# PSUM bank assignment and PE order for the last group's down-projection and the final RMS sum

A Trainium2 kernel in raw Bass, reviewed for correctness before it was run.

## The reference

~~~python
import math
import jax
import jax.numpy as jnp
from jax import lax
import numpy as np
D_MODEL = 2048
BATCH = 1
SEQ = 512
DEPTH = 1
HEAD_DIM = 128
DN_HEADS = 6
DIL_HEADS = 4
NSA_HEADS = 6
DN_WIDTH = DN_HEADS * HEAD_DIM
DIL_WIDTH = DIL_HEADS * HEAD_DIM
NSA_WIDTH = NSA_HEADS * HEAD_DIM
MIX_WIDTH = DN_WIDTH + DIL_WIDTH + NSA_WIDTH
DN_CONV = 4
DN_CHUNK = 64
DT_MIN = 1e-3
DT_MAX = 1e-1
DIL_PATTERNS = ((128, 1), (512, 4), (2048, 16))
NSA_KV_GROUPS = 2
NSA_Q_PER_KV = NSA_HEADS // NSA_KV_GROUPS
CMP_LEN = 32
CMP_STRIDE = 16
CMP_HIDDEN = 256
SLC_BLOCK = 64
SLC_TOPK = 16
SLC_LOCAL = 2
SLC_Q_BLOCK = 32
WIN = 512
NSA_KV_COLS = 3 * 2 * NSA_KV_GROUPS * HEAD_DIM
NSA_GATE_COLS = 3 * NSA_HEADS
IN_COLS = 3 * DN_WIDTH + DN_WIDTH + 2 * DN_HEADS + 3 * DIL_WIDTH + NSA_WIDTH + NSA_KV_COLS + NSA_GATE_COLS
REL_BUCKETS = 32
REL_MAX_DIST = 2048
N_BIAS_HEADS = DIL_HEADS + NSA_HEADS
D_FF = 5632
FFN_CONV = 3
Q_BLOCK = 128
EPS = 1e-6
NEG = -1e30
kernel_name = 'hybrid_deltanet_dilated_nsa_convffn'
def rmsnorm(x, g):
    xf = x.astype(jnp.float32)
    y = xf * lax.rsqrt(jnp.mean(xf * xf, axis=-1, keepdims=True) + EPS)
    return (y * g.astype(jnp.float32)).astype(x.dtype)
def l2norm(x):
    return x * lax.rsqrt(jnp.sum(x * x, axis=-1, keepdims=True) + EPS)
def causal_dwconv(x, w):
    k_w, c = w.shape
    return lax.conv_general_dilated(x, w[:, None, :].astype(x.dtype), window_strides=(1,),
                                    padding=[(k_w - 1, 0)], dimension_numbers=('NWC', 'WIO', 'NWC'),
                                    feature_group_count=c)
def rel_bucket(dist):
    max_exact = REL_BUCKETS // 2
    n = jnp.maximum(dist, 0)
    nf = jnp.maximum(n, 1).astype(jnp.float32)
    large = max_exact + (jnp.log(nf / max_exact) / math.log(REL_MAX_DIST / max_exact)
                         * (REL_BUCKETS - max_exact)).astype(jnp.int32)
    large = jnp.minimum(large, REL_BUCKETS - 1)
    return jnp.where(n < max_exact, n, large)
def masked_softmax(logits, mask):
    logits = jnp.where(mask, logits.astype(jnp.float32), NEG)
    m = jnp.max(logits, axis=-1, keepdims=True)
    p = jnp.exp(logits - m) * mask
    return p / jnp.maximum(jnp.sum(p, axis=-1, keepdims=True), 1e-30)
def split_cols(proj):
    sizes = (3 * DN_WIDTH, DN_WIDTH, DN_HEADS, DN_HEADS, 3 * DIL_WIDTH, NSA_WIDTH, NSA_KV_COLS, NSA_GATE_COLS)
    points = []
    acc = 0
    for s in sizes[:-1]:
        acc += s
        points.append(acc)
    return jnp.split(proj, points, axis=-1)
def chunk_gated_delta_rule(q, k, v, beta, g):
    B, H, S, dk = q.shape
    dv = v.shape[-1]
    C = DN_CHUNK
    N = S // C
    def to_chunks(t):
        return t.reshape((B, H, N, C) + t.shape[3:])
    q, k, v, beta, g = (to_chunks(t) for t in (q, k, v, beta, g))
    g = jnp.cumsum(g, axis=-1)
    k_beta = k * beta[..., None]
    v_beta = v * beta[..., None]
    causal = jnp.tril(jnp.ones((C, C), dtype=bool))
    decay = jnp.exp(jnp.where(causal, g[..., :, None] - g[..., None, :], -jnp.inf))
    eye = jnp.eye(C, dtype=q.dtype)
    a_mat = jnp.einsum('bhnid,bhnjd->bhnij', k_beta, k) * decay * (1.0 - eye)
    t_mat = lax.linalg.triangular_solve(eye + a_mat, jnp.broadcast_to(eye, a_mat.shape),
                                        left_side=True, lower=True, unit_diagonal=True)
    u = jnp.einsum('bhnij,bhnjd->bhnid', t_mat, v_beta)
    w = jnp.einsum('bhnij,bhnjd->bhnid', t_mat, k_beta * jnp.exp(g)[..., None])
    attn = jnp.einsum('bhnid,bhnjd->bhnij', q, k) * decay
    def step(state, xs):
        q_c, k_c, u_c, w_c, g_c, attn_c = xs
        v_new = u_c - jnp.einsum('bhck,bhkv->bhcv', w_c, state)
        o_c = (jnp.einsum('bhck,bhkv->bhcv', q_c * jnp.exp(g_c)[..., None], state)
               + jnp.einsum('bhij,bhjv->bhiv', attn_c, v_new))
        g_last = g_c[..., -1:]
        state = (state * jnp.exp(g_last)[..., None]
                 + jnp.einsum('bhck,bhcv->bhkv', k_c * jnp.exp(g_last - g_c)[..., None], v_new))
        return state, o_c
    xs = tuple(jnp.moveaxis(t, 2, 0) for t in (q, k, u, w, g, attn))
    state0 = jnp.zeros((B, H, dk, dv), q.dtype)
    _, o = lax.scan(step, state0, xs)
    return jnp.moveaxis(o, 0, 2).reshape(B, H, S, dv)
def gated_deltanet(qkv, z, b, a, conv_w, a_log, dt_bias, norm_g):
    B, S, _ = qkv.shape
    H, hd = DN_HEADS, HEAD_DIM
    f32 = jnp.float32
    qkv = jax.nn.silu(causal_dwconv(qkv, conv_w)).astype(f32)
    qkv = qkv.reshape(B, S, 3, H, hd).transpose(2, 0, 3, 1, 4)
    q = l2norm(qkv[0]) * hd ** -0.5
    k = l2norm(qkv[1])
    v = qkv[2]
    beta = jax.nn.sigmoid(b.astype(f32)).transpose(0, 2, 1)
    g = (-jnp.exp(a_log.astype(f32)) * jax.nn.softplus(a.astype(f32) + dt_bias.astype(f32))).transpose(0, 2, 1)
    o = chunk_gated_delta_rule(q, k, v, beta, g).transpose(0, 2, 1, 3)
    o = rmsnorm(o, norm_g) * jax.nn.silu(z.astype(f32).reshape(B, S, H, hd))
    return o.reshape(B, S, H * hd)
def dilated_attention(qkv, bias_tab):
    B, S, _ = qkv.shape
    H, hd = DIL_HEADS, HEAD_DIM
    f32 = jnp.float32
    qkv = qkv.astype(f32).reshape(B, S, 3, H, hd).transpose(2, 0, 3, 1, 4)
    q, k, v = qkv[0] * hd ** -0.5, qkv[1], qkv[2]
    tab = bias_tab.astype(f32)
    def block(bi):
        t = bi * Q_BLOCK + jnp.arange(Q_BLOCK)
        qb = lax.dynamic_slice_in_dim(q, bi * Q_BLOCK, Q_BLOCK, axis=2)
        outs, maxs, dens = [], [], []
        for window, dil in DIL_PATTERNS:
            j = jnp.arange(window // dil + 1)
            idx = t[:, None] - dil * j[None, :]
            valid = idx >= 0
            idx = jnp.maximum(idx, 0)
            kg = jnp.take(k, idx, axis=2)
            vg = jnp.take(v, idx, axis=2)
            logits = (jnp.einsum('bhqd,bhqjd->bhqj', qb, kg)
                      + tab[:, rel_bucket(dil * j)][None, :, None, :])
            logits = jnp.where(valid, logits, NEG)
            m = jnp.max(logits, axis=-1, keepdims=True)
            p = jnp.exp(logits - m) * valid
            den = jnp.sum(p, axis=-1, keepdims=True)
            outs.append(jnp.einsum('bhqj,bhqjd->bhqd', p, vg) / den)
            maxs.append(m)
            dens.append(den)
        m_all = maxs[0]
        for m_ in maxs[1:]:
            m_all = jnp.maximum(m_all, m_)
        wts = [d_ * jnp.exp(m_ - m_all) for d_, m_ in zip(dens, maxs)]
        num = wts[0] * outs[0]
        den_all = wts[0]
        for w_, o_ in zip(wts[1:], outs[1:]):
            num = num + w_ * o_
            den_all = den_all + w_
        return num / den_all
    o = lax.map(block, jnp.arange(S // Q_BLOCK))
    return o.transpose(1, 0, 3, 2, 4).reshape(B, S, H * hd)
def nsa_attention(q, kv, gate_logits, bias_tab, cmp_pos, cmp_w1, cmp_w2):
    B, S, _ = q.shape
    G, R, hd = NSA_KV_GROUPS, NSA_Q_PER_KV, HEAD_DIM
    f32 = jnp.float32
    qg = q.astype(f32).reshape(B, S, G, R, hd).transpose(0, 2, 3, 1, 4) * hd ** -0.5
    kv = kv.astype(f32).reshape(B, S, 3, 2, G, hd).transpose(2, 3, 0, 4, 1, 5)
    t = jnp.arange(S)
    tab = bias_tab.astype(f32)
    head_bias = tab.reshape(G, R, REL_BUCKETS)
    n_cmp = (S - CMP_LEN) // CMP_STRIDE + 1
    c_start = CMP_STRIDE * jnp.arange(n_cmp)
    blk_idx = c_start[:, None] + jnp.arange(CMP_LEN)[None, :]
    def compress(xs, i):
        blocks = jnp.take(xs, blk_idx, axis=2) + cmp_pos[i].astype(f32)
        hmid = jax.nn.gelu(jnp.einsum('bgcf,fh->bgch', blocks.reshape(B, G, n_cmp, CMP_LEN * hd),
                                      cmp_w1[i].astype(f32)))
        return jnp.einsum('bgch,hd->bgcd', hmid, cmp_w2[i].astype(f32))
    k_cmp = compress(kv[0, 0], 0)
    v_cmp = compress(kv[0, 1], 1)
    c_end = c_start + CMP_LEN - 1
    c_mask = c_end[None, :] <= t[:, None]
    c_bias = head_bias[:, :, rel_bucket(t[:, None] - c_end[None, :])]
    c_logits = jnp.einsum('bgrsd,bgcd->bgrsc', qg, k_cmp) + c_bias
    p_cmp = masked_softmax(c_logits, c_mask)
    o_cmp = jnp.einsum('bgrsc,bgcd->bgrsd', p_cmp, v_cmp)
    n_slc = S // SLC_BLOCK
    s_start = SLC_BLOCK * jnp.arange(n_slc)
    overlap = jnp.clip(jnp.minimum(c_start[:, None] + CMP_LEN, s_start[None, :] + SLC_BLOCK)
                       - jnp.maximum(c_start[:, None], s_start[None, :]), 0).astype(f32) / CMP_STRIDE
    imp = jnp.einsum('bgrsc,cj->bgsj', p_cmp, overlap)
    cur = t // SLC_BLOCK
    jb = jnp.arange(n_slc)
    forced = (jb[None, :] == 0) | ((jb[None, :] <= cur[:, None]) & (jb[None, :] > cur[:, None] - SLC_LOCAL))
    allowed = jb[None, :] <= cur[:, None]
    imp = jnp.where(forced, jnp.inf, jnp.where(allowed, imp, -jnp.inf))
    n_top = min(SLC_TOPK, n_slc)
    _, sel = lax.top_k(imp, n_top)
    sel_ok = sel <= cur[None, None, :, None]
    k_slc = kv[1, 0].reshape(B, G, n_slc, SLC_BLOCK, hd)
    v_slc = kv[1, 1].reshape(B, G, n_slc, SLC_BLOCK, hd)
    b_ix = jnp.arange(B)[:, None, None, None]
    g_ix = jnp.arange(G)[None, :, None, None]
    flat_bias = tab.reshape(-1)
    head_off = (jnp.arange(G)[:, None] * R + jnp.arange(R)[None, :])[None, :, :, None, None] * REL_BUCKETS
    in_blk = jnp.arange(SLC_BLOCK)
    def slc_step(bi):
        t0 = bi * SLC_Q_BLOCK
        tq = t0 + jnp.arange(SLC_Q_BLOCK)
        qb = lax.dynamic_slice_in_dim(qg, t0, SLC_Q_BLOCK, axis=3)
        sb = lax.dynamic_slice_in_dim(sel, t0, SLC_Q_BLOCK, axis=2)
        ok = lax.dynamic_slice_in_dim(sel_ok, t0, SLC_Q_BLOCK, axis=2)
        kg = k_slc[b_ix, g_ix, sb].reshape(B, G, SLC_Q_BLOCK, n_top * SLC_BLOCK, hd)
        vg = v_slc[b_ix, g_ix, sb].reshape(B, G, SLC_Q_BLOCK, n_top * SLC_BLOCK, hd)
        pos5 = sb[..., None] * SLC_BLOCK + in_blk
        mask5 = ok[..., None] & (pos5 <= tq[None, None, :, None, None])
        pos = pos5.reshape(B, G, SLC_Q_BLOCK, n_top * SLC_BLOCK)
        mask = mask5.reshape(B, G, SLC_Q_BLOCK, n_top * SLC_BLOCK)
        bias = flat_bias[head_off + rel_bucket(tq[None, None, :, None] - pos)[:, :, None]]
        logits = jnp.einsum('bgrqd,bgqkd->bgrqk', qb, kg) + bias
        p = masked_softmax(logits, mask[:, :, None])
        return jnp.einsum('bgrqk,bgqkd->bgrqd', p, vg)
    o_slc = lax.map(slc_step, jnp.arange(S // SLC_Q_BLOCK))
    o_slc = o_slc.transpose(1, 2, 3, 0, 4, 5).reshape(B, G, R, S, hd)
    k_win = jnp.pad(kv[2, 0], ((0, 0), (0, 0), (WIN, 0), (0, 0)))
    v_win = jnp.pad(kv[2, 1], ((0, 0), (0, 0), (WIN, 0), (0, 0)))
    span = Q_BLOCK + WIN
    rel = jnp.arange(Q_BLOCK)[:, None] + WIN - jnp.arange(span)[None, :]
    band = (rel >= 0) & (rel < WIN)
    w_bias = head_bias[:, :, rel_bucket(rel)]
    def win_step(bi):
        t0 = bi * Q_BLOCK
        qb = lax.dynamic_slice_in_dim(qg, t0, Q_BLOCK, axis=3)
        kb = lax.dynamic_slice_in_dim(k_win, t0, span, axis=2)
        vb = lax.dynamic_slice_in_dim(v_win, t0, span, axis=2)
        mask = band & ((t0 - WIN + jnp.arange(span)) >= 0)[None, :]
        logits = jnp.einsum('bgrqd,bgkd->bgrqk', qb, kb) + w_bias
        p = masked_softmax(logits, mask)
        return jnp.einsum('bgrqk,bgkd->bgrqd', p, vb)
    o_win = lax.map(win_step, jnp.arange(S // Q_BLOCK))
    o_win = o_win.transpose(1, 2, 3, 0, 4, 5).reshape(B, G, R, S, hd)
    gates = jax.nn.sigmoid(gate_logits.astype(f32)).reshape(B, S, G, R, 3).transpose(4, 0, 2, 3, 1)[..., None]
    o = gates[0] * o_cmp + gates[1] * o_slc + gates[2] * o_win
    return o.transpose(0, 3, 1, 2, 4).reshape(B, S, NSA_WIDTH)
def setup_inputs(seed: int = 0) -> dict:
    key = jax.random.key(seed)
    ks = jax.random.split(key, 17)
    f32 = jnp.float32
    L = DEPTH
    def nrm(k, shape, scale):
        return jax.random.normal(k, shape, f32) * scale
    dt = jnp.exp(jax.random.uniform(ks[5], (L, DN_HEADS), f32, minval=math.log(DT_MIN), maxval=math.log(DT_MAX)))
    return {
        'x': nrm(ks[0], (BATCH, SEQ, D_MODEL), 1.0),
        'norm1_g': 1.0 + nrm(ks[1], (L, D_MODEL), 0.02),
        'w_in': nrm(ks[2], (L, D_MODEL, IN_COLS), D_MODEL ** -0.5),
        'dn_conv': nrm(ks[3], (L, DN_CONV, 3 * DN_WIDTH), DN_CONV ** -0.5),
        'dn_a_log': jnp.log(jax.random.uniform(ks[4], (L, DN_HEADS), f32, minval=1.0, maxval=16.0)),
        'dn_dt_bias': dt + jnp.log(-jnp.expm1(-dt)),
        'dn_norm_g': 1.0 + nrm(ks[6], (L, HEAD_DIM), 0.02),
        'cmp_pos': nrm(ks[7], (L, 2, CMP_LEN, HEAD_DIM), 0.02),
        'cmp_w1': nrm(ks[8], (L, 2, CMP_LEN * HEAD_DIM, CMP_HIDDEN), (CMP_LEN * HEAD_DIM) ** -0.5),
        'cmp_w2': nrm(ks[9], (L, 2, CMP_HIDDEN, HEAD_DIM), CMP_HIDDEN ** -0.5),
        'w_out': nrm(ks[10], (L, MIX_WIDTH, D_MODEL), MIX_WIDTH ** -0.5),
        'norm2_g': 1.0 + nrm(ks[11], (L, D_MODEL), 0.02),
        'ffn_up': nrm(ks[12], (L, D_MODEL, 2 * D_FF), D_MODEL ** -0.5),
        'ffn_conv': nrm(ks[13], (L, FFN_CONV, 2 * D_FF), FFN_CONV ** -0.5),
        'ffn_down': nrm(ks[14], (L, D_FF, D_MODEL), D_FF ** -0.5),
        'rel_bias': nrm(ks[15], (N_BIAS_HEADS, REL_BUCKETS), 0.2),
        'final_g': 1.0 + nrm(ks[16], (D_MODEL,), 0.02),
    }
def reference(x, norm1_g, w_in, dn_conv, dn_a_log, dn_dt_bias, dn_norm_g, cmp_pos, cmp_w1, cmp_w2,
              w_out, norm2_g, ffn_up, ffn_conv, ffn_down, rel_bias, final_g):
    dil_bias = rel_bias[:DIL_HEADS]
    nsa_bias = rel_bias[DIL_HEADS:]
    for l in range(DEPTH):
        h = rmsnorm(x, norm1_g[l])
        proj = jnp.einsum('bsd,dp->bsp', h, w_in[l])
        dn_qkv, dn_z, dn_b, dn_a, dil_qkv, nsa_q, nsa_kv, nsa_g = split_cols(proj)
        o_dn = gated_deltanet(dn_qkv, dn_z, dn_b, dn_a, dn_conv[l], dn_a_log[l], dn_dt_bias[l], dn_norm_g[l])
        o_dil = dilated_attention(dil_qkv, dil_bias)
        o_nsa = nsa_attention(nsa_q, nsa_kv, nsa_g, nsa_bias, cmp_pos[l], cmp_w1[l], cmp_w2[l])
        mix = jnp.concatenate([o_dn, o_dil, o_nsa], axis=-1).astype(x.dtype)
        x = x + jnp.einsum('bsm,md->bsd', mix, w_out[l])
        h = rmsnorm(x, norm2_g[l])
        u = causal_dwconv(jnp.einsum('bsd,df->bsf', h, ffn_up[l]), ffn_conv[l])
        u_gate, u_val = jnp.split(u, 2, axis=-1)
        x = x + jnp.einsum('bsf,fd->bsd', jax.nn.silu(u_gate) * u_val, ffn_down[l])
    return rmsnorm(x, final_g)
_drawn_inputs = setup_inputs
def setup_inputs(seed=0):
    import zlib
    import numpy as np
    out = dict(_drawn_inputs(seed))
    spreads = {}
    factors = {'norm1_g': 4.112,
     'dn_norm_g': 7.334,
     'cmp_pos': 64.0,
     'norm2_g': 12.345,
     'final_g': 8.441,
     'rel_bias': 4.345}
    for name, (base, spread) in spreads.items():
        noise = np.random.default_rng([zlib.crc32(name.encode()), seed]).standard_normal(out[name].shape)
        drawn = base * np.exp(spread * noise) if base else spread * noise
        out[name] = jnp.asarray(drawn.astype(out[name].dtype))
    for name, factor in factors.items():
        out[name] = (out[name] * factor).astype(out[name].dtype)
    return out
~~~

## The kernel before

This version passed the check below.

Parts that the change does not touch are left out, as marked.

~~~python
import math
from contextlib import ExitStack, contextmanager
from itertools import islice
import numpy as np
import concourse.bass as bass
from concourse import mybir
F32 = mybir.dt.float32
F32R = mybir.dt.float32r
ALU = mybir.AluOpType
ACT = mybir.ActivationFunctionType
AX = mybir.AxisListType
P = 128
SEQ = 512
D_MODEL = 2048
HD = 128
TB = SEQ // P
KT = D_MODEL // P
DN_H, DIL_H, NSA_H, NSA_G = 6, 4, 6, 2
NSA_R = NSA_H // NSA_G
CHUNK = 128
N_CHUNK = SEQ // CHUNK
D_FF = 5632
FT = D_FF // P
GT = 4
N_GROUP = FT // GT
CMP_LEN, CMP_STRIDE, CMP_HID = 32, 16, 256
N_CMP = (SEQ - CMP_LEN) // CMP_STRIDE + 1
BUCKETS, REL_MAX = 32, 2048
EPS = 1e-6
SCALE = HD ** -0.5
BIG = 1e30
FILL_NORM, FILL_A, FILL_AT, FILL_Y, FILL_D, FILL_UW, FILL_C = 10, 2, 3, 2, 2, 3, 2
QW = 512
RING = 8
AHEAD = 4
TW_DIL, TW_NSA = 512, 896
YLEN = 1024
FFN_UNIT = 4 * DN_H + 3 * DIL_H + 6 * NSA_G + 2 * 4 + NSA_H + KT
C_G, C_BETA, C_GC, C_BG, C_KD = range(5)
WO_QUARTERS = ((0, 0), (1, 0), (0, 1), (1, 1), (0, 2), (1, 2), (2, 0), (2, 1), (2, 2), (0, 3), (1, 3), (2, 3))
LEVELS = (2, 4, 8, 16, 32, 64)
(K_ID, K_ONE, K_TRI, K_ML, K_MU, K_M1) = range(6)
K_LV = 6
N_CST = K_LV + len(LEVELS)
N_SMALL = 2 * DN_H + 3 * NSA_H
TICKS = {"dn_dve": 20, "dn_act": 4, "nsa_dve": 50, "dil_act": 10, "nsa_act": 6,
# ... lines 47 to 68 left out
def program(nc, t):
    with ExitStack() as ctx:
        def sem(name):
            return ctx.enter_context(nc.semaphore(name))
        def sb(c, name, shape, dt=F32):
            return c.enter_context(nc.sbuf_tensor(name, shape, dt))
# ... lines 75 to 84 left out
        bank = [ctx.enter_context(nc.psum_tensor(f"bank{i}", [P, QW], F32)) for i in range(8)]
        PB, W = bank[:4], bank[4:]
        ident, ones = cst[:, K_ID, :], cst[:, K_ONE, :]
        ob = [sb(ctx, f"head_out{g}", [P, SEQ]) for g in range(NSA_G)]
        mix_d = nc.dram_tensor("mix_scratch", (KT, P, SEQ), F32).ap()
        row_d = nc.dram_tensor("bias_row", (DIL_H + NSA_H, YLEN), F32)
        rows_d = nc.dram_tensor("bias_rows", (DIL_H + NSA_H, P, YLEN), F32)
# ... lines 92 to 194 left out
        X_PIECES = ((0, 1), (1, 4), (4, 8), (8, 12), (12, 16))
# ... lines 196 to 202 left out
        with ExitStack() as c1, nc.Block() as block:
# ... lines 204 to 209 left out
            THIRD_EARLY = 8
# ... lines 211 to 297 left out
        with ExitStack() as c2, nc.Block() as block:
            names = ("gb qp kp vp zs qT kT kbg kdec vb m1 D DT EG qg A AT T U Y attnT u wT vn sk osc cr").split()
            B = {n: sb(c2, f"dn_{n}", [P, SEQ]) for n in names}
            LT = sb(c2, "dn_LT", [P, len(LEVELS), SEQ])
            S = sb(c2, "dn_S", [P, P])
# ... lines 303 to 328 left out
            NL = len(LEVELS)
            QK_LEVEL = 4
            LO_LEVEL = (2, 2, 2, 2, 1, 1)
            EARLY = 14
# ... lines 333 to 410 left out
            def dn_pe(pe, h, next_units, first=False, last=False):
# ... lines 412 to 496 left out
                for c in range(N_CHUNK):
# ... lines 498 to 509 left out
                    nc.tensor.matmul(W[3][:, cc], B["attnT"][:, cc], B["vn"][:, cc],
                                     start=False, stop=True).then_inc(s_ps, 1)
                    fill(FILL_C - last)
                fill(1000)
                if last:
                    pe.wait_ge(osc_v, h + 1)
                    turn_out(pe, W[1])
            def turn_out(pe, dst):
                for b in range(TB):
                    m = nc.tensor.transpose(dst[:, b * P:(b + 1) * P], B["osc"][:, b * P:(b + 1) * P], ident)
# ... lines 520 to 555 left out
            def dn_act(act, h, splits, last):
# ... lines 557 to 588 left out
                for b in range(TB):
                    alink(act, nc.scalar.activation(trash[:], W[3][:, b * P:(b + 1) * P], ACT.Square,
                                                    accum_out=ssq[:, b:b + 1]))
                nc.scalar.activation(rms[:], ssq[:], ACT.Sqrt, bias=eps_t[:], scale=1.0 / HD).then_inc(o_a, 1)
                act.wait_ge(o_a, h + 1)
            def scale_q(dve, h, part):
                if part < 2:
                    half = slice(part * SEQ // 2, (part + 1) * SEQ // 2)
# ... lines 597 to 602 left out
            def head_out(dve, h, src):
# ... lines 604 to 608 left out
                dve.wait_ge(o_v, h + 2)
            def dn_dve(dve, h, splits, last, first=False):
                left = [min(splits, EARLY)]
                def sp_lo(n):
# ... lines 613 to 623 left out
                step(nc.vector.tensor_tensor(v3(B["D"][:]), v3(B["m1"][:]), c3b(K_ML), ALU.add))
                nc.vector.tensor_tensor(v3(B["DT"][:]), v3(B["m1"][:]), c3b(K_MU), ALU.add).then_inc(masks_v, 1)
                dve.wait_ge(tr_ps, 2 * h + 1)
                nc.vector.tensor_tensor(v3(B["vb"][:]), v3(W[3][:]), bc(hp[:, C_BETA, :], P), ALU.mult)\
# ... lines 628 to 640 left out
                def level_mask(lv):
                    dve.wait_ge(at_a, h + 1)
                    nc.vector.tensor_tensor(v3(LT[:, lv, :]), v3(B["AT"][:]), c3b(K_LV + lv), ALU.mult).then_inc(lt_v, 1)
                def turned_k(dst, scale):
                    dve.wait_ge(tr_ps, 2 * h + 2)
                    nc.vector.tensor_tensor(v3(B[dst][:]), v3(W[1][:]), bc(hp[:, scale, :], P), ALU.mult)\
# ... lines 647 to 676 left out
                for c in range(N_CHUNK):
# ... lines 678 to 684 left out
                    nc.vector.scalar_tensor_tensor(S[:], S[:], B["EG"][:, end:end + 1], W[2][:, 0:P],
                                                   ALU.mult, ALU.add).then_inc(s_v, 1)
                    for _ in range(4):
                        next(convs, None)
# ... lines 689 to 915 left out
        MIX_EARLY = [*range(DN_H + DIL_H)] + [DN_H + DIL_H + NSA_R * g + r for r in range(NSA_R - 1) for g in range(NSA_G)]
        MIX_LATE = [DN_H + DIL_H + NSA_R * g + NSA_R - 1 for g in range(NSA_G)]
        MIX_ORDER = MIX_EARLY + MIX_LATE
# ... lines 919 to 924 left out
        WO_FRONT = [(u, kt) for u, q in WO_QUARTERS for kt in range(4 * q, 4 * q + 4)]
# ... lines 926 to 938 left out
        with ExitStack() as c4, nc.Block() as block:
# ... lines 940 to 963 left out
            UNITS = 12
            BLOCKS_AT = (5, 8)
            V_UNITS = (5, 7, 9, 11)
            K_UNITS = tuple(u for u in range(UNITS) if u not in V_UNITS)
# ... lines 968 to 972 left out
            Q_CMP = Q4 + 4 * (UNITS - 3)
            Q_HEAD = Q_CMP + 2 * W1Q + 8
            STEPS = 4 * TB
            NSA_FILLS = (1, 2) * (STEPS // 2)
            WO_FILLS = (0,) * 5 + (1,) + (2,) * 10
            WO_EARLY = WO_FRONT[:24]
            MIX_AT = 2
            WO_SPLIT_AT = (8, 10, 12, 14)
# ... lines 981 to 987 left out
            def nsa_pe(pe, r, last):
# ... lines 989 to 995 left out
                n0 = N4 + 4 * r
                def group(i):
                    return i // 2, i % 2
                def step_scores(t):
# ... lines 1000 to 1017 left out
                for g in range(NSA_G):
                    pe.wait_ge(c_pt, 2 * r + g + 1)
                    nc.tensor.matmul(PB[2 + g][:], vc[:, g, :], PTc[:, g, :], start=True, stop=False).then_inc(c_o, 1)
                for t in range(STEPS):
                    i, b = t // TB, t % TB
# ... lines 1023 to 1181 left out
            def _(pe):
# ... lines 1183 to 1194 left out
                for i in range(2):
                    pe.wait_ge(cb_l, i + 1)
                    evicted(pe, UNITS - 2 + i)
                    for q in range(W1Q):
                        s = pe_q.n % RING
                        pe.wait_ge(lo_done, pe_q.at(1))
                        for ll in range(2):
                            l = 2 * q + ll
# ... lines 1203 to 1238 left out
            KV_DST = [lg[:, 0], lg[:, 2], lg[:, 1], lg[:, 3], kT[0][0][:], qs[0][:], kT[0][1][:], qs[1][:],
# ... lines 1240 to 1321 left out
        CG = D_MODEL // QW
        HALF = SEQ // 2
        FAR, FARQ = 4, 4 * FFN_UNIT
        STEPQ, N_STEP = 18, CG * (N_GROUP - 1)
# ... lines 1326 to 1342 left out
        PAIR_AT = (8, 0, 2, 4)
        H2A = GT
        def h2(d, part):
            a = PAIR_AT[d // 4]
            return y[:, a:a + 2, d % 4, part, :]
# ... lines 1348 to 1353 left out
        def far_hi(act, src):
            if act_q.n >= FARQ + FAR:
                act.wait_ge(q_used, act_q.at(1 - FAR))
            nc.scalar.activation(f_hi[:, act_q.n % FAR, :], src, ACT.Copy).then_inc(hi_done, 1)
            act_q.n += 1
        def far_lo(dve, src):
            dve.wait_ge(hi_done, dve_q.at(1))
            s = dve_q.n % FAR
            nc.vector.tensor_tensor(f_lo[:, s, :], src, f_hi[:, s, :].bitcast(F32), ALU.subtract).then_inc(lo_done, 1)
            dve_q.n += 1
        def unit_hi(act, n=1):
# ... lines 1365 to 1376 left out
        def square(act, d):
            act.wait_ge(ss_v, d + 1)
            nc.scalar.activation(sq[:], x1[:, d, :], ACT.Square).then_inc(sq_a, 1)
        def add_square(dve, d):
            dve.wait_ge(sq_a, d + 1)
            dve.wait_ge(ss_v, d + 1)
            nc.vector.tensor_tensor(ssq[:], ssq[:], sq[:], ALU.add).then_inc(ss_v, 1)
        def residual(dve, d):
            dve.wait_ge(q_used, Q5 + (4 * (d + 1) if d > 1 else 10 + d))
            nc.vector.tensor_tensor(x1[:, d, :], x1[:, d, :], PB[d % 4][:], ALU.add).then_inc(wo_free, 1)
            dve.wait_ge(wo_free, 4 + d + 1)
        with nc.Block() as block:
# ... lines 1389 to 1407 left out
            def _(act):
# ... lines 1409 to 1418 left out
                act.wait_ge(g2_in, 48)
                act.wait_ge(lo_done, FARQ)
                for d in range(H2A):
                    h2_high(act, d)
            @block.vector
            def _(dve):
# ... lines 1425 to 1427 left out
                dve.wait_ge(m_lo, KT)
                nc.vector.memset(ssq[:], 0.0).then_inc(ss_v, 1)
                for d in range(KT):
                    if d < KT - 2:
# ... lines 1432 to 1444 left out
        QS = Q7 + 8 * GT
        QF = QS + STEPQ * N_STEP
        class Step:
            def __init__(self, k):
                self.k = k
            def at(self, mult, off):
                return mult * self.k + off
            def group(self):
                return self.k // CG + 1
        def g_tile(group, j):
            return g[:, 6 if j == 3 else 3 * (group % 2) + j, :, :]
        def piece(ap, n):
            return ap[:, n * QW:(n + 1) * QW]
        SOURCES = (piece(BX11, 0), piece(BX11, 1), piece(BX12, 0), piece(BX12, 1), piece(BD, 0),
# ... lines 1459 to 1461 left out
        LAST = (piece(BX11, 0), piece(BX11, 1), piece(BX12, 0), piece(BX12, 1),
# ... lines 1463 to 1465 left out
        with ExitStack() as c7, nc.Block() as block:
# ... lines 1467 to 1477 left out
            SQ_SUMMED, SQ_SLOTS = KT - 4, 8
            OUT_PIECES = (*((d, d + 2) for d in range(0, KT - 2, 2)), (KT - 2, KT - 1), (KT - 1, KT))
# ... lines 1480 to 1483 left out
            def first_up_pe(pe):
                for u in range(2 * GT):
                    if u < 4:
                        pe.wait_ge(wo_free, 4 + KT - 4 + u + 1)
                    else:
                        pe.wait_ge(sc_v, u - 3)
                    for kt in range(KT):
                        s = pe_q.n % FAR
                        if u == 0:
                            pe.wait_ge(h2_v, kt + 1)
                        if kt % 4 == 0:
                            pe.wait_ge(lo_done, pe_q.at(1))
                        k = slice(kt % 4 * P, (kt % 4 + 1) * P)
                        for n, (w, part) in enumerate(((f_hi, 0), (f_lo, 0), (f_hi, 1))):
                            m = nc.tensor.matmul(pair3(PB[u % 4][:]), w[:, s, k], h2(kt, part),
                                                 start=(kt == 0 and n == 0), stop=(kt == KT - 1 and n == 2))
                        if kt % 4 == 3:
                            m.then_inc(q_used, 1)
                            pe_q.n += 1
                    if u == 0:
                        pe.wait_ge(ss_v, KT + 1)
                        nc.tensor.matmul(W[0][:], ones_f[:], ssq[:], start=True, stop=True).then_inc(rms_ps, 1)
            def product_pe(pe, bank, moving, wide, fresh, done):
                both, main = bank[:], bank[:, 0:HALF]
                for half in range(2):
                    s = pe_q.n % FAR
                    pe.wait_ge(lo_done, pe_q.at(1))
                    for kt in range(4):
                        w_h, w_l = (w[:, s, kt * P:(kt + 1) * P] for w in (f_hi, f_lo))
                        x = y[:, moving[half], kt]
                        new, last = fresh and half == 0 and kt == 0, done and half == 1 and kt == 3
                        if wide:
                            nc.tensor.matmul(both, w_h, x.rearrange("p h n -> p (h n)"),
                                             start=new, stop=last, skip_group_check=True)
                        else:
                            nc.tensor.matmul(main, w_h, x[:, 0, :], start=new, stop=False, skip_group_check=True)
                            nc.tensor.matmul(main, w_h, x[:, 1, :], start=False, stop=False, skip_group_check=True)
                        m = nc.tensor.matmul(main, w_l, x[:, 0, :], start=False, stop=last, skip_group_check=True)
                    m.then_inc(q_used, 1)
                    pe_q.n += 1
            def down_quarter_pe(pe, st, group, kt, ends=False):
                s = pe_q.n % FAR
                pe.wait_ge(lo_done, pe_q.at(1))
                if st.k % CG == 0:
                    pe.wait_ge(gl_v, st.at(1, kt + 1))
                x = g_tile(group, kt)
                for b in range(4):
                    if kt == 0:
                        pe.wait_ge(dn_free, st.at(4, b + 1))
                    for n, (w, part) in enumerate(((f_hi, 0), (f_lo, 0), (f_hi, 1))):
                        m = nc.tensor.matmul(W[b][:], w[:, s, b * P:(b + 1) * P], x[:, part, :],
                                             start=(kt == 0 and n == 0), stop=(kt == GT - 1 and n == 2))
                    if ends and kt == GT - 1 and b < 3:
                        m.then_inc(dn_ps, 1)
                m.then_inc(q_used, 1)
                pe_q.n += 1
            def step_pe(pe, st):
                A, Bk, C = PB[st.k % 2], PB[2], PB[3]
                down = st.k // CG
                pe.wait_ge(cp_a, st.at(5, 1))
                product_pe(pe, A, Y11, False, True, False)
                pe.wait_ge(c_v, st.at(3, 1))
                product_pe(pe, Bk, Y21, True, True, True)
                down_quarter_pe(pe, st, down, 0)
                pe.wait_ge(cp_a, st.at(5, 7))
                product_pe(pe, A, T2, True, False, False)
                pe.wait_ge(c_v, st.at(3, 2))
                product_pe(pe, C, T1, False, True, False)
                down_quarter_pe(pe, st, down, 1)
                pe.wait_ge(cp_a, st.at(5, 9))
                product_pe(pe, C, Y22, True, False, True)
                down_quarter_pe(pe, st, down, 2)
                pe.wait_ge(t_lo, 8)
                pe.wait_ge(cp_a, st.at(5, 8))
                product_pe(pe, A, T3, True, False, False)
                down_quarter_pe(pe, st, down, 3)
                pe.wait_ge(cp_a, st.at(5, 10))
                product_pe(pe, A, T4, True, False, True)
            def tap_of(group, v, k, j):
                n = (v * 3 + k) * GT + j
                return fwg[:, group % 2, n:n + 1]
            def tap(act, v, group, j):
                nc.scalar.activation((cg, cv)[v], us[v], ACT.Copy, scale=tap_of(group, v, 2, j)).then_inc(tap_a, 1)
            def step_hi(act, st, j):
                n = j % STEPQ
                late = STEPQ if j >= STEPQ else 0
                one = 16 * (2 if late else 1)
                two = 32 if late else 0
                if n == 0:
# ... lines 1573 to 1592 left out
            LAST_READY = {4: (in_x21, 1), 6: (in_x22, 1), 8: (in_da, 1), 9: (in_db, 1), 10: (in_x11, 2), 12: (in_x12, 2),
                          14: (in_x21, 2)}
            def last_hi(act, n):
                if n in LAST_READY:
                    signal, times = LAST_READY[n]
                    per_step = 2 if signal in (in_da, in_db) else 1
                    act.wait_ge(signal, IN0 + 16 * (per_step * N_STEP + times))
                far_hi(act, LAST[n])
            def halves(bank):
                return bank[:].rearrange("p (h n) -> p h n", h=2)
            def copy_out(act, dst, src):
                nc.scalar.activation(dst, src, ACT.Copy).then_inc(cp_a, 1)
            def step_act(act, st):
                A, C = PB[st.k % 2], PB[3]
# ... lines 1607 to 1623 left out
                act.wait_ge(q_used, q(9))
                act.wait_ge(c_v, st.at(3, 3))
                copy_out(act, p5[:], C[:, 0:HALF])
                act.wait_ge(prod_v, st.at(1, 4))
                nc.scalar.activation(g_tile(pup, pj)[:, 0, :], cg, ACT.Copy).then_inc(gh_a, 1)
                for n in (13, 14, 15, 16):
                    step_hi(act, st, n)
                if j == 0 and up > 1:
                    act.wait_ge(taps_in, 16 * (up - 1))
                act.wait_ge(sc_v, st.at(2, 9))
                act.wait_ge(gl_v, st.at(1, 4))
                tap(act, 0, up, j)
                step_hi(act, st, 17)
                step_hi(act, st, 18)
                act.wait_ge(q_used, q(15))
                act.wait_ge(c_v, st.at(3, 5))
                copy_out(act, UV1_LOW, halves(A))
                act.wait_ge(conv_v7, st.at(2, 9))
# ... lines 1642 to 1648 left out
            def scale_up(dve, v):
                nc.vector.tensor_tensor(us[v], us[v], r2[:], ALU.mult).then_inc(sc_v, 1)
            def conv_up(dve, v, done, group, j):
                dst, u = (cg, cv)[v], us[v]
                dve.wait_ge(sc_v, done)
# ... lines 1654 to 1656 left out
                nc.vector.scalar_tensor_tensor(dst[:, 2:SEQ], u[:, 0:SEQ - 2], tap_of(group, v, 0, j),
                                               dst[:, 2:SEQ], ALU.mult, ALU.add).then_inc(conv_v7, 1)
            def product_gate(dve, n):
                dve.wait_ge(silu7, n)
                dve.wait_ge(conv_v7, n + n)
                nc.vector.tensor_tensor(cg, cg, cv, ALU.mult).then_inc(prod_v, 1)
            def gate_lo(dve, n, group, j):
                dve.wait_ge(gh_a, n)
                dve.wait_ge(prod_v, n)
                x = g_tile(group, j)
                nc.vector.tensor_tensor(x[:, 1, :], cg, x[:, 0, :].bitcast(F32), ALU.subtract).then_inc(gl_v, 1)
            def down_add(dve, st, b):
                d = 4 * (st.k % CG) + b
                dve.wait_ge(q_used, st.at(STEPQ, QS + 16))
                dve.wait_ge(dn_free, st.at(4, 4 + b))
                nc.vector.tensor_tensor(x1[:, d, :], x1[:, d, :], W[b][:], ALU.add).then_inc(dn_free, 1)
            def first_sum(dve, st):
                dve.wait_ge(in_x21, st.at(16, IN0 + 16))
                dve.wait_ge(in_x22, st.at(16, IN0 + 16))
                nc.vector.tensor_tensor(BX21, BX21, BX22, ALU.add).then_inc(s_v, 1)
            def second_sum(dve, st):
                dve.wait_ge(s_v, st.at(4, 1))
                dve.wait_ge(in_x11, st.at(16, IN0 + 16))
                dve.wait_ge(lo_done, st.at(STEPQ, QS + 2))
                nc.vector.tensor_tensor(BX11, BX21, BX11, ALU.subtract).then_inc(s_v, 1)
            def fourth_sum(dve, st):
                dve.wait_ge(s_v, st.at(4, 2))
                dve.wait_ge(lo_done, st.at(STEPQ, QS + 4))
                nc.vector.tensor_tensor(BX12, BX12, BX11, ALU.subtract).then_inc(s_v, 1)
            def third_sum(dve, st):
                dve.wait_ge(lo_done, st.at(STEPQ, QS + 9))
                nc.vector.tensor_tensor(BX21, BX22, BX11, ALU.subtract).then_inc(s_v, 1)
            def added(dve, dst, src):
                link(dve, nc.vector.tensor_tensor(dst, dst, src, ALU.add))
            def corner(dve, dst, src):
                nc.vector.tensor_tensor(dst, dst, src, ALU.add).then_inc(c_v, 1)
            def step_dve(dve, st, nxt, before=True):
                up, j = st.k // CG + 1, st.k % CG
                pup, pj = (up, j - 1) if j else (up - 1, GT - 1)
                prev = Step(st.k - 1)
                def add(b):
                    if before:
                        down_add(dve, prev, b)
                add(1)
                step_lo(dve, 4)
                add(2)
                dve.wait_ge(cp_a, st.at(5, 6))
                dve.wait_ge(c_v, st.at(3, 3))
                if before:
                    added(dve, uv, low)
# ... lines 1707 to 1721 left out
                dve.wait_ge(q_used, st.at(STEPQ, QS + 4))
                dve.wait_ge(cp_a, st.at(5, 7))
                added(dve, ug[:, 0:HALF], PB[2][:, 0:HALF])
                corner(dve, ug[:, 0:HALF], PB[2][:, HALF:])
# ... lines 1726 to 1734 left out
                dve.wait_ge(q_used, st.at(STEPQ, QS + 12))
                dve.wait_ge(cp_a, st.at(5, 8))
                added(dve, ug[:, HALF:], low[:, HALF:])
                added(dve, ug[:, HALF:], PB[3][:, 0:HALF])
                corner(dve, ug[:, HALF:], PB[3][:, HALF:])
                dve.wait_ge(c_v, st.at(3, 5))
                scale_up(dve, 0)
                step_lo(dve, 16)
# ... lines 1743 to 1746 left out
                step_lo(dve, 18)
                dve.wait_ge(cp_a, st.at(5, 10))
                corner(dve, uv[:, HALF:], p5[:])
                step_lo(dve, 19)
# ... lines 1751 to 1761 left out
            T_ORDER = {T1: 0, T2: 1, T4: 2, T3: 3}
            def t_high(act, T, a, src):
                nc.scalar.activation(y[:, T[a], :, 0, :], src, ACT.Copy).then_inc(t_hi, 1)
            def t_low(dve, T, a, src):
                dve.wait_ge(t_hi, 2 * T_ORDER[T] + a + 1)
                nc.vector.tensor_tensor(y[:, T[a], :, 1, :], src, y[:, T[a], :, 0, :].bitcast(F32), ALU.subtract).then_inc(t_lo, 1)
            def t_raw(dve, d, col, dst, minus):
                nc.vector.scalar_tensor_tensor(dst, x1[:, d, col:col + HALF], g2[:, d:d + 1], minus, ALU.mult, ALU.subtract)\
                    .then_inc(h2_v, 1)
# ... lines 1771 to 1783 left out
            def _(sp):
                load_units(sp, FFN_UNIT + 2 * GT)
                src = t["ffn"]
                def load(dst, row, a, n, signal):
                    s = src[row, :, a * QW:(a + n) * QW] if isinstance(row, int) else \
                        src[bass.ds(row, 1), :, a * QW:(a + n) * QW].rearrange("u p n -> p (u n)")
                    sp.dma_start(dst, s).then_inc(signal, 16)
                load(piece(BD, 0), 0, 8, 1, in_da)
                load(piece(BD, 1), 0, 9, 1, in_db)
                sp.wait_ge(lo_done, QS - 4)
                load(BX11, 0, 0, 2, in_x11)
                load(BX12, 0, 2, 2, in_x12)
                sp.wait_ge(lo_done, QS)
                load(BX21, 0, 4, 2, in_x21)
                load(BX22, 0, 6, 2, in_x22)
                for s in range(N_STEP):
                    def split(n):
                        sp.wait_ge(lo_done, s * STEPQ + (QS + n))
                    split(5)
                    load(piece(BD, 0), s, 10, 1, in_da)
                    sp.wait_ge(s_v, s * 4 + 4)
                    load(BX11, s + 1, 0, 2, in_x11)
                    if s % CG == 1 and s // CG + 2 < N_GROUP:
                        group = s // CG + 2
                        sp.wait_ge(conv_v7, 8 * (group - 1))
                        sp.dma_start(fwg[:, group % 2, :], t["ffn_conv"][:, group, :]).then_inc(taps_in, 16)
                    split(10)
                    load(piece(BD, 1), s, 11, 1, in_db)
                    split(12)
                    load(BX12, s + 1, 2, 2, in_x12)
                    split(13)
                    load(piece(BD, 0), s + 1, 8, 1, in_da)
                    split(15)
                    load(BX21, s + 1, 4, 2, in_x21)
                    split(16)
                    load(piece(BD, 1), s + 1, 9, 1, in_db)
                    split(18)
                    load(BX22, s + 1, 6, 2, in_x22)
                sp.wait_ge(lo_done, QF + 2)
                load(BX11, N_STEP, 10, 2, in_x11)
                sp.wait_ge(lo_done, QF + 4)
                load(BX12, N_STEP + 1, 0, 2, in_x12)
                sp.wait_ge(lo_done, QF + 6)
                load(BX21, N_STEP + 1, 2, 2, in_x21)
                for a, e in OUT_PIECES:
                    sp.wait_ge(fin_v, e)
                    sp.dma_start(t["out"][:, a:e, :], x1[:, a:e, :]).then_inc(out_s, 16)
                sp.wait_ge(out_s, 16 * len(OUT_PIECES))
            @block.tensor
            def _(pe):
                first_up_pe(pe)
                pe.wait_ge(t_lo, 6)
                for k in range(N_STEP):
                    step_pe(pe, Step(k))
                for c in range(CG):
                    for kt in range(GT):
                        down_quarter_pe(pe, Step(N_STEP + c), N_GROUP - 1, kt, True)
                pe.wait_ge(ss_v, KT + 1 + SQ_SUMMED)
                nc.tensor.matmul(PB[0][:], ones_f[:], ssq[:], start=True, stop=False)
                for d in range(SQ_SUMMED, KT):
                    pe.wait_ge(sq_a, KT + d + 1)
                    m = nc.tensor.matmul(PB[0][:], ones_f[:], fin_square(d), start=False, stop=(d == KT - 1))
                m.then_inc(rms_ps, 1)
            def t1_first(act, k):
                nc.scalar.activation(t2f[:, k // 4, k % 4, 0, :], x1[:, k, 0:HALF], ACT.Copy, scale=g2[:, k:k + 1])\
                    .then_inc(h2_a, 1)
            def t3_first(act, k):
                nc.scalar.activation(t3f[:, k // 4, k % 4, :], x1[:, k, HALF:], ACT.Copy, scale=g2[:, k:k + 1])\
                    .then_inc(h2_a, 1)
            def between_act(act, j, half, n):
                if (j, half) == (0, 1):
                    t1_first(act, 2 * n)
                    t1_first(act, 2 * n + 1)
                elif (j, half) == (2, 0):
                    T = (T1, T2)[n // 2]
                    act.wait_ge(h2_v, KT + 24)
                    t_high(act, T, n % 2, (t1f, t2f)[n // 2][:, n % 2, :, 1, :])
                elif (j, half) == (2, 1):
                    if n < 2:
                        t_high(act, T4, n, t4f[:, n, :, 1, :])
                    t3_first(act, 2 * n)
                    t3_first(act, 2 * n + 1)
            def between_dve(dve, j, half, n):
                if (j, half) == (0, 1):
                    t1_raw(dve, 2 * n)
                    t1_raw(dve, 2 * n + 1)
                elif (j, half) == (1, 0):
                    t2_raw(dve, 2 * n)
                    t2_raw(dve, 2 * n + 1)
                elif (j, half) == (1, 1):
                    t4_raw(dve, 2 * n)
                    t4_raw(dve, 2 * n + 1)
                elif (j, half) == (2, 0):
                    T = (T1, T2)[n // 2]
                    t_low(dve, T, n % 2, (t1f, t2f)[n // 2][:, n % 2, :, 1, :])
# ... lines 1879 to 1885 left out
            def _(act):
# ... lines 1887 to 1890 left out
                for j in range(GT):
# ... lines 1892 to 1897 left out
                    else:
                        act.wait_ge(gl_v, j)
                    act.wait_ge(sc_v, 2 * j + 1)
                    tap(act, 0, 0, j)
# ... lines 1902 to 1909 left out
                    if j < GT - 1:
                        act.wait_ge(sc_v, 2 * j + 2)
                        tap(act, 1, 0, j)
                        act.wait_ge(prod_v, j + 1)
                        nc.scalar.activation(g_tile(0, j)[:, 0, :], cg, ACT.Copy).then_inc(gh_a, 1)
                act.wait_ge(q_used, QS)
                act.wait_ge(cp_a, 5)
                copy_out(act, uv, PB[3][:])
                act.wait_ge(h2_v, KT + 32)
# ... lines 1919 to 1926 left out
                act.wait_ge(prod_v, st.at(1, 4))
                nc.scalar.activation(g_tile(N_GROUP - 1, GT - 1)[:, 0, :], cg, ACT.Copy).then_inc(gh_a, 1)
                for n in range(5, 8):
                    last_hi(act, n)
                for d in range(KT):
                    if d % 4 == 0 and 0 < d < KT - 4:
                        for n in range(d + 4, d + 8):
                            last_hi(act, n)
                    act.wait_ge(dn_free, 4 + 4 * N_STEP + d + 1)
                    if d >= SQ_SLOTS:
                        act.wait_ge(ss_v, KT + 1 + d - SQ_SLOTS + 1)
                    nc.scalar.activation(fin_square(d), x1[:, d, :], ACT.Square).then_inc(sq_a, 1)
                act.wait_ge(rms_ps, 2)
                nc.scalar.activation(r2[:], PB[0][:], ACT.Sqrt, bias=eps_t[:], scale=1.0 / D_MODEL).then_inc(rms_root, 1)
            def square_sum(dve, d):
                dve.wait_ge(sq_a, KT + d + 1)
                if d:
                    dve.wait_ge(ss_v, KT + 1 + d)
                    nc.vector.tensor_tensor(ssq[:], ssq[:], fin_square(d), ALU.add).then_inc(ss_v, 1)
                else:
                    nc.vector.tensor_copy(ssq[:], fin_square(d)).then_inc(ss_v, 1)
            @block.vector
            def _(dve):
# ... lines 1950 to 1955 left out
                for j in range(GT):
# ... lines 1957 to 1973 left out
                        product_gate(dve, j + 1)
                        gate_lo(dve, j + 1, 0, j)
                    else:
                        dve.sem_inc(cp_a, 5)
                        dve.sem_inc(c_v, 1)
                        for n in range(4):
                            step_lo(dve, n)
                            if n == 2:
                                first_sum(dve, Step(0))
                        second_sum(dve, Step(0))
                dve.wait_ge(cp_a, 6)
                dve.sem_inc(c_v, 2)
                for k in range(N_STEP):
                    step_dve(dve, Step(k), Step(k + 1) if k < N_STEP - 1 else None, k > 0)
                st = Step(N_STEP)
                dve.wait_ge(cp_a, st.at(5, 6))
                dve.wait_ge(c_v, st.at(3, 3))
                added(dve, uv, low)
                scale_up(dve, 1)
                conv_up(dve, 1, st.at(2, 8), N_GROUP - 1, GT - 1)
                product_gate(dve, st.at(1, 4))
                far_lo(dve, LAST[4])
                gate_lo(dve, st.at(1, 4), N_GROUP - 1, GT - 1)
                for n in range(5, 8):
                    far_lo(dve, LAST[n])
                for c in range(CG):
                    if 0 < c < CG - 1:
                        for n in range(4):
                            far_lo(dve, LAST[4 * c + 4 + n])
                    for b in range(4):
                        if b < 3:
                            dve.wait_ge(dn_ps, 3 * c + b + 1)
                        else:
                            dve.wait_ge(q_used, QF + 4 * (c + 1))
                        dve.wait_ge(dn_free, 4 + 4 * N_STEP + 4 * c + b)
                        dst = x1[:, 4 * c + b, :]
                        nc.vector.tensor_tensor(dst, dst, W[b][:], ALU.add).then_inc(dn_free, 1)
                        if 0 < 4 * c + b < SQ_SUMMED:
                            square_sum(dve, 4 * c + b - 1)
                    if c == CG - 2:
                        square_sum(dve, SQ_SUMMED - 1)
                dve.wait_ge(rms_root, 2)
                nc.vector.reciprocal(r2[:], r2[:]).then_inc(rms_ok, 1)
                dve.wait_ge(rms_ok, 2)
                for d in range(KT):
                    nc.vector.scalar_tensor_tensor(x1[:, d, :], x1[:, d, :], fg[:, d:d + 1], r2[:], ALU.mult, ALU.mult)\
                        .then_inc(fin_v, 1)
def rel_bucket(dist):
    exact = BUCKETS // 2
    n = np.maximum(dist, 0)
    nf = np.maximum(n, 1).astype(np.float32)
    large = exact + (np.log(nf / np.float32(exact)) / np.float32(math.log(REL_MAX / exact))
                     * np.float32(BUCKETS - exact)).astype(np.int32)
    return np.where(n < exact, n, np.minimum(large, BUCKETS - 1))
def constant_tiles():
    i, j = np.arange(P)[:, None], np.arange(P)[None, :]
    def level(b):
        return (i // (2 * b) == j // (2 * b)) & ((i // b) % 2 == 1) & ((j // b) % 2 == 0)
    out = np.zeros((P, N_CST, P), np.float32)
    out[:, K_ID] = i == j
    out[:, K_ONE] = 1
    out[:, K_TRI] = i <= j
    out[:, K_ML] = np.where(i > j, 0, BIG)
    out[:, K_MU] = np.where(i <= j, 0, -BIG)
    out[:, K_M1] = level(1)
    for n, b in enumerate(LEVELS):
        out[:, K_LV + n] = level(b).T
    return out
def bias_columns():
    d = TW_DIL - 1 - np.arange(YLEN)
    out = np.zeros((BUCKETS + 2, YLEN), np.float32)
    out[rel_bucket(d), np.arange(YLEN)] = d >= 0
    count = (d <= 128).astype(int) + (d % 4 == 0) + (d % 16 == 0)
# ... lines 2047 to 2103 left out
def kernel(x, norm1_g, w_in, dn_conv, dn_a_log, dn_dt_bias, dn_norm_g, cmp_pos, cmp_w1, cmp_w2,
# ... lines 2105 to 2134 left out
    t = {k: nc.dram_tensor(f"in_{k}", a.shape, mybir.dt.from_np(a.dtype), kind="ExternalInput").ap()
         for k, a in arrays.items()}
    t["out"] = nc.dram_tensor("out", (P, KT, SEQ), F32, kind="ExternalOutput").ap()
# ... lines 2138 to 2141 left out
~~~

## The change

The last FFN group's four down-projection column blocks used to share the `W` banks, so each block waited for VectorE to drain the one before it. The new `last_quarter_pe` alternates between the `PB` banks, idle once the Strassen-like steps end, and the `W` banks, so TensorE can run one block ahead of the residual adds. `last_bank(c, b)` gives PE and VectorE the same mapping, and c = 0 takes each `PB` bank in the order in which the last step frees it. The first matmul of the final RMS sum moves ahead of the last weight quarter, to take it off the tail.

~~~diff
--- before.py
+++ after.py
@@ -1520,9 +1520,9 @@
                             nc.tensor.matmul(main, w_h, x[:, 1, :], start=False, stop=False, skip_group_check=True)
                         m = nc.tensor.matmul(main, w_l, x[:, 0, :], start=False, stop=last, skip_group_check=True)
                     m.then_inc(q_used, 1)
                     pe_q.n += 1
-            def down_quarter_pe(pe, st, group, kt, ends=False):
+            def down_quarter_pe(pe, st, group, kt):
                 s = pe_q.n % FAR
                 pe.wait_ge(lo_done, pe_q.at(1))
                 if st.k % CG == 0:
                     pe.wait_ge(gl_v, st.at(1, kt + 1))
@@ -1532,9 +1532,32 @@
                         pe.wait_ge(dn_free, st.at(4, b + 1))
                     for n, (w, part) in enumerate(((f_hi, 0), (f_lo, 0), (f_hi, 1))):
                         m = nc.tensor.matmul(W[b][:], w[:, s, b * P:(b + 1) * P], x[:, part, :],
                                              start=(kt == 0 and n == 0), stop=(kt == GT - 1 and n == 2))
-                    if ends and kt == GT - 1 and b < 3:
+                m.then_inc(q_used, 1)
+                pe_q.n += 1
+            def last_bank(c, b):
+                return PB[(0, 2, 3, 1)[b]] if c % 2 == 0 else W[b]
+            def last_quarter_pe(pe, c, kt):
+                s = pe_q.n % FAR
+                pe.wait_ge(lo_done, pe_q.at(1))
+                if c == 0:
+                    pe.wait_ge(gl_v, N_STEP + kt + 1)
+                x = g_tile(N_GROUP - 1, kt)
+                for b in range(4):
+                    if kt == 0:
+                        if c:
+                            pe.wait_ge(dn_free, 4 * N_STEP + 4 * (c - 1) + b + 1)
+                        elif b == 0:
+                            pe.wait_ge(cp_a, 6 + 5 * (N_STEP - 1))
+                        elif b < 3:
+                            pe.wait_ge(c_v, 3 * N_STEP + b)
+                        else:
+                            pe.wait_ge(cp_a, 6 + 5 * N_STEP)
+                    for n, (w, part) in enumerate(((f_hi, 0), (f_lo, 0), (f_hi, 1))):
+                        m = nc.tensor.matmul(last_bank(c, b)[:], w[:, s, b * P:(b + 1) * P], x[:, part, :],
+                                             start=(kt == 0 and n == 0), stop=(kt == GT - 1 and n == 2))
+                    if kt == GT - 1 and b < 3:
                         m.then_inc(dn_ps, 1)
                 m.then_inc(q_used, 1)
                 pe_q.n += 1
             def step_pe(pe, st):
@@ -1836,11 +1859,12 @@
                 for k in range(N_STEP):
                     step_pe(pe, Step(k))
                 for c in range(CG):
                     for kt in range(GT):
-                        down_quarter_pe(pe, Step(N_STEP + c), N_GROUP - 1, kt, True)
-                pe.wait_ge(ss_v, KT + 1 + SQ_SUMMED)
-                nc.tensor.matmul(PB[0][:], ones_f[:], ssq[:], start=True, stop=False)
+                        if (c, kt) == (CG - 1, GT - 1):
+                            pe.wait_ge(ss_v, KT + 1 + SQ_SUMMED)
+                            nc.tensor.matmul(PB[0][:], ones_f[:], ssq[:], start=True, stop=False)
+                        last_quarter_pe(pe, c, kt)
                 for d in range(SQ_SUMMED, KT):
                     pe.wait_ge(sq_a, KT + d + 1)
                     m = nc.tensor.matmul(PB[0][:], ones_f[:], fin_square(d), start=False, stop=(d == KT - 1))
                 m.then_inc(rms_ps, 1)
@@ -2006,9 +2030,9 @@
                         else:
                             dve.wait_ge(q_used, QF + 4 * (c + 1))
                         dve.wait_ge(dn_free, 4 + 4 * N_STEP + 4 * c + b)
                         dst = x1[:, 4 * c + b, :]
-                        nc.vector.tensor_tensor(dst, dst, W[b][:], ALU.add).then_inc(dn_free, 1)
+                        nc.vector.tensor_tensor(dst, dst, last_bank(c, b)[:], ALU.add).then_inc(dn_free, 1)
                         if 0 < 4 * c + b < SQ_SUMMED:
                             square_sum(dve, 4 * c + b - 1)
                     if c == CG - 2:
                         square_sum(dve, SQ_SUMMED - 1)
~~~

## The check

The check is the build for the chip, then a run in the instruction-level simulator with its race detector on. The run must end, and the outputs must be finite and agree with the reference within bounds. The ways it can end:

A. it passes
B. a data race: two accesses to the same memory (SBUF, PSUM or DRAM) that nothing orders, a PSUM bank conflict among them
C. a semaphore race: a wait that different increments can meet, or an increment or clear that is not ordered with a wait and can change what the wait sees
D. deadlock or hang: instructions wait on each other for ever, whether the build finds the cycle, the simulator stops, or the run times out
E. NaN or inf turns up in an output or on the way
F. wrong values: finite, but they differ from the reference by more than the check allows
G. a read of memory that was never written or still holds another tile's data, or an access out of bounds
H. the build refuses the kernel: no space, an operand or instruction that the hardware rules do not allow, or a check of the builder such as low-precision accumulation
I. the chip stops the program with an error

## The review, before the run

Constants: `N_GROUP` = 11, `CG` = 4, `N_STEP` = 40. Step k uses A = `PB[k % 2]`, so step 38 ends on `PB[0]` and step 39 on `PB[1]`.

**First use of the PB banks (c = 0).** This is the riskiest part, because the old `dn_free` wait is replaced by four bank-specific waits.
- `cp_a` reaches 6 before step 0, and each step adds five copies, so step k's last copy makes it 5k+11. The existing `pe.wait_ge(cp_a, st.at(5, 1))` agrees: step k+2 waits for 5k+11 before reusing the same A.
- b = 0, `PB[0]`: needs 5·38+11 = 201. The code waits `6 + 5 * (N_STEP - 1)` = 201.
- b = 1, `PB[2]`: its last reader is step 39's first `corner`. `c_v` starts at 3 and gains 3 per step, so that value is 3·39+4 = 121. The code waits `3 * N_STEP + 1` = 121.
- b = 2, `PB[3]`: its last reader is the second `corner`, value 122, and the code waits 122. ACT's `p5` read of this bank was already waited for before Y22 in step 39.
- b = 3, `PB[1]`: needs 5·39+11 = 206. The code waits `6 + 5 * N_STEP` = 206.
- The visible VectorE tail reads `uv` and `low`, which ACT's copies write, and never A itself. `cp_a` therefore covers `PB[1]`.

**Reuse for c = 1, 2, 3.** Tail add (c, b) leaves `dn_free` at 4+160+4c+b+1. PE waits 160+4(c−1)+b+1.
- c = 1: 161+b, which is step 39's add out of `W[b]`.
- c = 2: 165+b, the c = 0 add out of the same `PB` bank.
- c = 3: 169+b, the c = 1 add out of `W[b]`.

All three match exactly. VectorE reads `last_bank(c, b)`, the same function. `dn_ps` still rises for b < 3 and `q_used` for b = 3, so its waits keep their meaning.

**RMS matmul moved forward.** It overwrites `PB[0]`, last read by add (2, 0).
- `ss_v >= KT + 1 + SQ_SUMMED` = 29 is reached by `square_sum(11)`. That waits for ACT's square of d = 11, which waits `dn_free` 176. Add (2, 0) left 173, so the read is ordered before the write.
- `ssq` is final at that point.
- The (3, 3) matmuls that follow go to `W`. Their `start=True` clears other banks, and the open sum in `PB[0]` survives. The Trainium skill's PSUM page limits that clear to the written bank and quadrants.

**Deadlock.**
- PE waits for `ss_v` before unit 15. `square_sum(11)` needs the c = 2 adds and ACT's `last_hi(12..15)`, which need `q_used` up to QF+12. PE issued all of that before c = 3, so there is no cycle.
- The squares of d = 12..15 need c = 3 outputs, and PE consumes them only after `last_quarter_pe(pe, 3, 3)`.
- Least trusted place: PE's unit 0 now needs `cp_a` 206. A cycle would form if ACT issued that copy after `last_hi(act, 4)`, which needs `q_used` QF+1. The copy's exact line is left out. Step 39's earlier copies are in `step_act`, and the five-per-step numbering puts the fifth there too. VectorE waits for 206 before `far_lo(dve, LAST[4])`, which fits the copy coming first. The few hidden lines of ACT's tail fit the T3 highs, the step loop, the tap and `last_hi(4)`.
- `gl_v` 44 for kt = 3 depends on unit 0, not on unit 3.

**Other checks.**
- `gl_v` at c = 0 keeps the value `N_STEP + kt + 1`.
- The weight ring still uses `lo_done`, `q_used` and `pe_q` one unit per quarter.
- No remaining call passes the removed `ends` argument.
- Each bank's first matmul is `start=True` over the full bank, so nothing stale is added.
- Each output block keeps its order of accumulation, so numerics do not change.
- Each of the new waits is on a semaphore that at that stage has a single incrementing engine.

Chances: A 90%, B 3%, C 1%, D 3%, E 0.5%, F 1.5%, G 0.5%, H 0.5%, I 0%.

Forecast: A

## The result

The version passed the check. It also gave the right result on a Trainium2 chip.

## Which parts matter

Each of these was run through the same check:

- the change without its part at lines 2010 to 2010 (from `nc.vector.tensor_tensor(dst, dst, W[b][:], ALU.add).then_inc(dn_free, `) of the kernel before: failed with a data race ("PsumBankConflict: PSUM bank conflict (core 0): DVE READ(bank4) and the earlier PE WRITE(bank4) both use PSUM bank 4, partitions 0-31, and nothing orders them: the earlier instruction is PE instruction #12232 and engine DVE is only synchronized with PE instructions through #12229. Two engines may not access one 2048-byte PSUM bank within the same 32-partition quadrant at the same time, reads included and whether or not their bytes overlap (here partitions 0-127 on PE and 0-127 on DVE): the bank is one single-ported RAM per partition and the hardware does ")

## Why

**VectorE's bank choice.** PE and VectorE both name the bank through `last_bank(c, b)`. Had the tail add kept `W[b]`, VectorE would have read `W` banks in c = 0 and c = 2, where the results are in `PB`. The order then breaks as well: PE's writes of `W[b]` in c = 1 and c = 3 would wait only for adds that come before those extra reads.

This was run. With that line left out, the check reported VectorE reading bank 4, which is `W[0]`, against a PE write of the same bank that nothing ordered. The message names no trip. So the two sides have to change together.

**First writes of the `PB` banks (c = 0).** Each wait names that bank's last reader.
- `PB[0]` is A of step 38. Step k's last `cp_a` value is 5k+11, so 201 is needed, and `6 + 5 * (N_STEP - 1)` is 201.
- `PB[2]` and `PB[3]` are last read by the first two corners of step 39. `c_v` starts at 3 and rises by three per step, so the values are 121 and 122. `pe.wait_ge(c_v, 3 * N_STEP + b)` gives exactly these.
- `PB[1]` is A of step 39, and 206 is waited for by `6 + 5 * N_STEP`.

The order `(0, 2, 3, 1)` belongs to these waits. A plain `(0, 1, 2, 3)` would put b = 1 on `PB[1]` behind a `c_v` wait that does not cover ACT's last copy out of that bank (not run).

**Later writes.** PE waits for `4 * N_STEP + 4 * (c - 1) + b + 1`. The tail add (c, b) leaves `dn_free` at 165 + 4c + b.
- c = 1 waits for 161 + b, the last step's add out of `W[b]`.
- c = 2 waits for 165 + b, the c = 0 add out of the same `PB` bank.
- c = 3 waits for 169 + b, the c = 1 add out of `W[b]`.

Taken alone, a `dn_free` wait one count lower for a given b would not cover the previous read of that bank. PE's `lo_done` wait at the start of the same quarter is for a split that VectorE issues after those adds, so the check might not show such a slip (not run).

**The RMS matmul moved forward.** It writes `PB[0]`, last read by add (2, 0), which leaves `dn_free` at 173. It waits for `ss_v` 29, which `square_sum(11)` reaches. That sum waits for ACT's square of d = 11, and the square waits for `dn_free` 176. The read is therefore finished.

At that moment the four sums of c = 3 are open, with kt 0 to 2 issued, and they are in `W` because c is odd. The RMS matmul carries `start=True`. By the Trainium skill's PSUM page such a matmul clears the written bits only in its own bank, on the quadrants it writes, so the open sums keep theirs. With the parity of `last_bank` reversed, block (3, 0) would be open in `PB[0]` itself, and the RMS matmul would overwrite its partial sum (not run).

**No cycle at the moved wait.** `square_sum(11)` comes after the c = 2 adds and before the c = 3 adds in VectorE's code. What it needs from PE is at most `q_used` QF+12, the end of c = 2. PE issues that before it reaches the `ss_v` wait.

**What is not settled.** Only VectorE's bank choice was taken out on its own. No run tests the `cp_a`, `c_v` and `dn_free` waits or the moved matmul separately. For these the passing check and the arithmetic above are the evidence.

## On a chip

Little is left open here: this version also gave the right result on a Trainium2 chip, as the result above states. The Trainium skill's PSUM page says that the chip does not arbitrate two engines on one bank and quadrant but raises an error and may return wrong data, so one good run supports the order without proving every wait. No timing is shown, so whether the tail became shorter is open.

## The review in hindsight

The forecast of A was right. What decided it was giving every reused bank its last reader and comparing counts: 201, 121, 122 and 206 for c = 0, then 161 + b, 165 + b and 169 + b. The review also tied VectorE to the same map ("VectorE reads `last_bank(c, b)`, the same function"), and the run with that line left out shows that the tie carries weight.

There is one real flaw. The review says of the matmuls after the moved one: "Their `start=True` clears other banks". They are the kt = 3 quarter, and `start=(kt == 0 and n == 0)` is false there. The matmul with `start=True` is the moved RMS matmul, and the sums at risk are the c = 3 blocks open in `W`. The rule it took from the PSUM page, a clear confined to the written bank, covers that direction too, so the conclusion stands.

## What to carry to other kernels

When a result is moved to alternating PSUM banks, change the writer and the reader through one shared map: with only the reader's line left out, the check found a bank conflict. For each new first use of a bank, name its last reader and compute the semaphore value that this reader leaves. When a matmul that opens a sum is moved in among others, list the sums open at that point and see that none shares its bank and quadrants, since such a matmul clears the written bits there.
